# A change to a kernel

A Trainium2 kernel in raw Bass. Each change is traced through the code before it is run; then its result is given, and at the end why.

## The inputs

From the reference program:

~~~python
D_MODEL = 1024
BATCH = 1
SEQ = 2048
DEPTH = 1
DEC_BATCH = 1
DEC_SEQ = 64
PAST_LEN = 512
CHUNK = 64
N_BAND_PAST = 8
BAND_PAST = N_BAND_PAST * CHUNK
N_HEADS_A = 8
HEAD_DIM = 64
D_ATTN = N_HEADS_A * HEAD_DIM
MAX_REL = 256
N_REL = 2 * MAX_REL + 1
D_RNN = 512
N_RNN_BLOCKS = 8
RNN_BLOCK = D_RNN // N_RNN_BLOCKS
CONV_W = 4
RG_C = 8.0
D_FF = 2816
FFN_CONV_W = 3
EPS = 1e-6
NEG_INF = -1e30
D_IN = 3 * D_ATTN + 2 * D_RNN + 2 * D_MODEL
SPLIT_POINTS = (D_ATTN, 2 * D_ATTN, 3 * D_ATTN, 3 * D_ATTN + D_RNN,
                3 * D_ATTN + 2 * D_RNN, 3 * D_ATTN + 2 * D_RNN + D_MODEL)
kernel_name = "hybrid_chunk_band_rglru_convffn_step"
~~~

The reference program's inputs, by name, type and shape:

~~~text
x_prompt: float32 [1, 2048, 1024]
x_sample: float32 [1, 64, 1024]
c_prompt: float32 [1, 1024]
c_sample: float32 [1, 1024]
cache_k: float32 [1, 1, 512, 8, 64]
cache_v: float32 [1, 1, 512, 8, 64]
state_rnn_conv: float32 [1, 1, 3, 512]
state_rnn_h: float32 [1, 1, 512]
state_ffn_conv: float32 [1, 1, 2, 5632]
mod_mix_w: float32 [1, 1024, 3072]
mod_mix_b: float32 [1, 3072]
norm_mix_g: float32 [1, 1024]
w_in: float32 [1, 1024, 4608]
rel_bias_table: float32 [1, 513, 8]
rnn_conv_w: float32 [1, 4, 512]
rnn_conv_b: float32 [1, 512]
rnn_gate_a_w: float32 [1, 8, 64, 64]
rnn_gate_a_b: float32 [1, 512]
rnn_gate_x_w: float32 [1, 8, 64, 64]
rnn_gate_x_b: float32 [1, 512]
rnn_lambda: float32 [1, 512]
w_branch: float32 [1, 1024, 1024]
w_out: float32 [1, 1024, 1024]
mod_ffn_w: float32 [1, 1024, 3072]
mod_ffn_b: float32 [1, 3072]
norm_ffn_g: float32 [1, 1024]
ffn_up_w: float32 [1, 1024, 5632]
ffn_conv_w: float32 [1, 3, 5632]
ffn_conv_b: float32 [1, 5632]
ffn_down_w: float32 [1, 2816, 1024]
final_norm_g: float32 [1024]
~~~

## The kernel

This version passes the check below. Parts that the changes do not touch are left out, as marked.

~~~python
from contextlib import ExitStack
import concourse.bass as bass
from concourse import mybir
ALU = mybir.AluOpType
ACT = mybir.ActivationFunctionType
F32 = mybir.dt.float32
F16 = mybir.dt.float16
ds = bass.ds
P = 128
D = 1024
KT = D // P
TP, TS = 2048, 64
# ... lines 13 to 15 left out
NJ = 4
# ... lines 17 to 23 left out
CS = 1.0 / (WS * XS)
MASKED = 1e30
ARENA = 53200
TH, CE, NE, CF = T // 2, 176, 6, 352
WSF, XS2 = 64.0, 2.0
CSF = 1.0 / (WSF * XS2)
# ... lines 30 to 41 left out
def build(nc, a):
    ctx = ExitStack()
    with ctx:
        def sem(name):
            return ctx.enter_context(nc.semaphore(name))
        arena = ctx.enter_context(nc.sbuf_tensor("arena", [P, ARENA], F32))
        ps = ctx.enter_context(nc.psum_tensor("ps", [P, 8, 512], F32))
# ... lines 49 to 74 left out
        modraw, at = carve(at, 64)
# ... lines 76 to 81 left out
        def at_(o, n, dt=F32):
            return carve(HB + o, n, dt)[0]
        hTc = at_(0, 7 * 4 * 2 * TH, F16).rearrange("p (c k s t) -> p c k s t", c=7, k=4, s=2)
        mw = at_(0, 16 * D).rearrange("p (f k m) -> p f k m", f=16, k=KT)
# ... lines 86 to 101 left out
        praw = [at_(37888, D), at_(38912, D)]
# ... lines 103 to 108 left out
            return [at_(b + o, n, dt) for b in (0, 33792)]
        qs = [v.rearrange("p (h t) -> p h t", h=2) for v in of_set(0, 2 * T, F16)]
        khh = [v.rearrange("p (h t) -> p h t", h=2) for v in of_set(2112, 2 * KEYS, F16)]
        kll = [v.rearrange("p (h t) -> p h t", h=2) for v in of_set(4736, 2 * KEYS, F16)]
        vv = [v.rearrange("p (i d) -> p i d", d=P) for v in of_set(7360, 21 * P)]
        bias = [v.rearrange("p (h n) -> p h n", h=2) for v in of_set(10048, 2 * BAND)]
        craw = at_(12544, PAST)
        mixT = at_(16896, KT * 2 * T, F16).rearrange("p (k s t) -> p k s t", k=KT, s=2)
        pr = at_(45120, 2 * BAND).rearrange("p (h n) -> p h n", h=2)
        pt = at_(46400, 2 * BAND).rearrange("p (h n) -> p h n", h=2)
        osb = at_(47680, P)
        mark, least, sm, rs = (at_(47808 + 2 * i, 2) for i in range(4))
# ... lines 121 to 129 stand in the diff
        mstage = at_(43008, 2 * T, F16).rearrange("p (s t) -> p s t", s=2)
        sig = at_(45120, 4 * 512).rearrange("p (b g t) -> p b g t", b=2, g=2)
        mrg = at_(47168, 2 * 512).rearrange("p (b t) -> p b t", b=2)
        wo_raw = [at_((33792, 41984)[m % 2], D).rearrange("p (k m) -> p k m", k=KT) for m in range(KT)]
        mT01 = [at_(o, 8 * 2 * CE, F16).rearrange("p (k s t) -> p k s t", k=KT, s=2) for o in (34816, 14080)]
        def e_bank(u):
            return u if u < 8 else (0, 1, 2, 3, 6, 7)[(u - 8) % 6]
        xb = [at_(29568 + 1408 * b, 8 * CE).rearrange("p (k t) -> p k t", k=KT) for b in range(2)]
        sq = at_(32384, 8 * CE).rearrange("p (k t) -> p k t", k=KT)
        tsum = at_(33792, 4 * 4 * CE).rearrange("p (c k t) -> p c k t", c=4, k=4)
        wo = [at_((36864, 48192, 49216, 50240, 37888, 38912, 39936, 40960)[m], 2 * D, F16)
              .rearrange("p (k s m) -> p k s m", k=KT, s=2) for m in range(KT)]
# ... lines 142 to 144 left out
        fraw = [at_(41984, D), at_(29568, D)]
# ... lines 146 to 163 left out
        q_d = nc.dram_tensor("queries", (NJ, P, 2, T), F16, kind="Internal").ap()
        k_d = nc.dram_tensor("keys", (NJ, P, 2, T), F16, kind="Internal").ap()
        v_d = nc.dram_tensor("values", (NT + 1, P, 512), F32, kind="Internal").ap()
        th_d = nc.dram_tensor("gates", (KT, P, 2, T), F32, kind="Internal").ap()
        rnn_d = nc.dram_tensor("recurrent_outputs", (NJ, P, 2, T), F16, kind="Internal").ap()
# ... lines 169 to 177 left out
        dmw_loaded = xr_loaded[0:2]
# ... lines 179 to 236 left out
        kc_ready = sem("kc_ready")
# ... lines 238 to 245 left out
        o_ready = sem("o_ready")
        ot_filled = sem("ot_filled")
        ot_hi = sem("ot_hi")
        ot_ready = sem("ot_ready")
        d_loaded, th_loaded = mw_loaded[0:2], mw_loaded[2:4]
        mix_loaded = sem("mix_loaded")
        d_hi = sem("d_hi")
        d_split = sem("d_split")
        d_filled = sem("d_filled")
        d_dve = sem("d_dve")
        d_step = sem("d_step")
        d_mhi = sem("d_mhi")
        d_mlo = sem("d_mlo")
        m_stored = sem("m_stored")
# ... lines 260 to 266 stand in the diff
        mt_last = sem("mt_last")
        mt_loaded = [sem(f"mt_loaded{i}") for i in range(2)]
        res_loaded = [sem(f"res_loaded{i}") for i in range(2)]
        x1_stored = [sem(f"x1_stored{i}") for i in range(2)]
        e_filled = sem("e_filled")
        e_x1 = sem("e_x1")
        norm_sq = sem("norm_sq")
        e_tree = sem("e_tree")
        norm_ss = sem("norm_ss")
        norm_std = sem("norm_std")
        norm_rs = sem("norm_rs")
        e_h = sem("e_h")
        e_mod = sem("e_mod")
# ... lines 280 to 337 left out
        def keep_above_zero(engine, s, n):
            if not isinstance(n, int) or n > 0:
                engine.wait_ge(s, n)
# ... lines 341 to 347 left out
                self.sample = self.p == NT
                self.rows = TS if self.sample else P
                self.q0 = P * self.p
                self.w = PAST + TS if self.sample else min(BAND, P * (self.p + 1))
                self.k0 = TP if self.sample else max(0, self.p - 4) * P
                self.v0 = NT if self.sample else max(0, self.p - 4)
                self.b0 = 0 if self.sample else BAND - self.w
                self.tile = u // 2
        NU = NUNIT * NJ
        def wide(n):
            return sum(Unit(k).w > 512 for k in range(n))
        A_ORDER, B_ORDER = (0, 1, 7, 5), (3, 4, 2, 6)
        N_SEQ = [("A", 0)] + [t for p in range(1, NE) for t in (("A", p), ("B", p - 1))] + [("B", NE - 1)]
# ... lines 361 to 372 stand in the diff
        VST = [value_stores(NT), value_stores(NT - 1)]
        @block.sync
        def _(sp):
            def column_group(e):
                sp.dma_start(xr[e % NX], a["x_cols"][:, :, e % 2, CE * (e // 2):CE * (e // 2) + CE]
                             .rearrange("k p t -> p k t")).then_inc(xr_loaded[e % NX], 16)
            sp.dma_start(par, a["params"]).then_inc(par_loaded, 16)
            sp.dma_start(tab[0:8, :], a["rel_table"]).then_inc(tab_loaded, 16)
            column_group(0)
            column_group(1)
            for g in range(4):
                if g == 3:
                    sp.dma_start(wv_raw, a["w_v"]).then_inc(wv_loaded, 16)
# ... lines 386 to 468 left out
            def heads_in(j):
                b = j % 2
                s = at_loaded[b]
                for g, half in enumerate((slice(0, 64), slice(64, 128))):
                    for h in range(2):
                        sp.dma_start(qs[b][half, h, :], q_d[j, 64 * h:64 * h + 64, (h + g) % 2]).then_inc(s, 16)
                    for to, part in ((khh[b], 0), (kll[b], 1)):
                        for t0, t1, k0 in ((0, TP, 0), (TP, T, TP + PAST)):
                            sp.dma_start(to[half, :, k0:k0 + t1 - t0],
                                         k_d[j, :, part, t0:t1].rearrange("(h p) t -> p h t", p=64)).then_inc(s, 16)
                sp.dma_start(vv[b][:, 0:NT, :], v_d[0:NT, :, P * j:P * j + P].rearrange("i p d -> p i d")).then_inc(s, 16)
                sp.dma_start(vv[b][0:TS, NT + 4, :], v_d[NT, 0:TS, P * j:P * j + P]).then_inc(s, 16)
                sp.dma_start(vv[b][:, NT:NT + 4, :], a["cache_v"][:, :, j, :].rearrange("c p d -> p c d")).then_inc(s, 16)
                sp.dma_start(bias[b], band_d[:, 2 * j:2 * j + 2, :]).then_inc(bias_loaded, 16)
            def cached_keys(j):
                if j:
                    sp.wait_ge(kc_ready, j)
                sp.dma_start(craw, a["cache_kT"][j]).then_inc(kc_loaded, 16)
            def later_tile(n):
# ... lines 488 to 494 stand in the diff
            sp.wait_ge(k_stored, 32 * NJ)
            for i in range(2):
                sp.wait_ge(v_stored[i], 16 * VST[i])
            sp.wait_ge(band_stored, 16)
            heads_in(0)
            sp.wait_ge(p_filled, p_done(NR - 1, 6, 2))
            for s in range(2):
                sp.dma_start(crowv[:, s, :], a["c"][s:s + 1, :].to_broadcast([P, D])).then_inc(crow_loaded, 16)
            later_tile(0)
            cached_keys(0)
            gate_row(NR - 1, 0)
            gate_row(NR - 1, 1)
            sp.wait_ge(kf_stored, 32 * NJ)
            sp.wait_ge(th_stored[0], 32 * KT)
            sp.wait_ge(th_stored[1], 32 * KT)
            sp.wait_ge(rnn_stored, 112 * NJ)
            later_tile(1)
# ... lines 512 to 517 left out
            for j in range(NJ):
                if j == NJ - 1:
                    for k in range(NJ):
                        sp.dma_start(mixT[:, NJ + k], rnn_d[k]).then_inc(mix_loaded, 16)
                    sp.wait_ge(o_filled, NUNIT * (NJ - 1))
                    merge_tile(0)
                    merge_tile(1)
                if j + 1 < NJ:
# ... lines 526 to 529 left out
                for n in range(ADA_SP[j], ADA_SP[j + 1]):
                    later_tile(n)
            sp.dma_start(a["rnn_hold"], hold_conv).then_inc(hold_stored, 16)
            def out_tile(m):
                if m >= 2:
                    sp.wait_ge(e_split, m - 1)
                sp.dma_start(wo_raw[m], a["w_out"][m]).then_inc(e_loaded[m % 2], 16)
            def merged_tile(to, e, k0, k1, s):
                p, h = e // 2, e % 2
                sp.dma_start(to[:, k0:k1], merged_d[:, k0:k1, :, h, CE * p:CE * p + CE])\
                    .then_inc(s, 16)
            def x_tile(e):
                p, h = e // 2, e % 2
                sp.dma_start(xb[h], a["x_cols"][:, :, h, CE * p:CE * p + CE].rearrange("k p t -> p k t"))\
                    .then_inc(res_loaded[h], 16)
            sp.wait_ge(ot_ready, (NT + 1) * NJ)
# ... lines 546 to 553 stand in the diff
                    if m + 2 < KT:
                        out_tile(m + 2)
# ... lines 556 to 562 stand in the diff
            x_tile(1)
            sp.wait_ge(e_split, KT)
            sp.wait_ge(m_stored, 64 * KT)
            sp.wait_ge(mt_last, 2)
            for e in range(2 * NE):
                p, h = e // 2, e % 2
                if e + 2 < 2 * NE:
                    sp.wait_ge(e_filled, 8 * e + (8 if e >= 2 else 1))
                    merged_tile(mTe[h], e + 2, 0, KT, mt_loaded[h])
                if e == 2 * NE - 2:
                    sp.wait_ge(e_filled, 8 * e + 8)
                    sp.dma_start(fraw[0], a["w_up"][0].rearrange("p k m -> p (k m)")).then_inc(p_loaded[0], 16)
                sp.wait_ge(e_x1, 8 * e + 8)
# ... lines 576 to 660 left out
        def _(pool):
# ... lines 662 to 676 left out
                pool.wait_ge(n_mod, 2 * p + 2)
                if p:
                    pool.wait_ge(n_lo, N_COUNT[p - 1, 6])
                pool.tensor_tensor(tsum0[:, 0], tb[0], xa, ALU.subtract).then_inc(n_sum, 1)
                pool.tensor_tensor(tsum0[:, 1], tb[1], tb[0], ALU.subtract).then_inc(n_sum, 1)
                pool.wait_ge(n_sum, 4 * p + 1)
                pool.tensor_tensor(tsum0[:, 2], tb[1], tsum0[:, 0], ALU.subtract).then_inc(n_sum, 1)
                pool.wait_ge(n_sum, 4 * p + 3)
                pool.tensor_tensor(tsum0[:, 3], tsum0[:, 2], xz, ALU.subtract).then_inc(n_sum, 1)
            for p in range(NE):
                block_sums0(p)
            def cached_halves(j):
# ... lines 689 to 695 stand in the diff
                for h in range(2):
                    own, other = slice(64 * h, 64 * h + 64), slice(64 - 64 * h, 128 - 64 * h)
                    pool.wait_ge(kc_hi, 4 * j + 2)
                    pool.tensor_copy(khh[b][other, h, cols], khh[b][own, h, cols])
                    pool.tensor_tensor(kll[b][own, h, cols], craw[own], khh[b][own, h, cols], ALU.subtract).then_inc(kc_hi, 1)
                pool.wait_ge(kc_hi, 4 * j + 4)
                for h in range(2):
# ... lines 703 to 731 stand in the diff
                if p:
                    pool.wait_ge(e_lo, 7 * p)
                pool.tensor_tensor(tsum[:, 0], tb[0], xa, ALU.subtract).then_inc(e_sum, 1)
                pool.tensor_tensor(tsum[:, 1], tb[1], tb[0], ALU.subtract).then_inc(e_sum, 1)
                pool.wait_ge(e_sum, 4 * p + 1)
                pool.tensor_tensor(tsum[:, 2], tb[1], tsum[:, 0], ALU.subtract).then_inc(e_sum, 1)
                pool.wait_ge(e_sum, 4 * p + 3)
                pool.tensor_tensor(tsum[:, 3], tsum[:, 2], xz, ALU.subtract).then_inc(e_sum, 1)
            for p in range(NE):
                block_sums(p)
        @block.scalar
        def _(act):
# ... lines 744 to 753 left out
            def root0(e):
                act.wait_ge(n_ss, e + 1)
                act.activation(nstd, ps[:, 1 + e % 2, 0:CE], ACT.Sqrt, scale=1.0 / D, bias=epsc).then_inc(n_std, 1)
            def modulate0(e):
# ... lines 758 to 761 left out
                for k in range(KT):
                    for src, t0, t1 in ((0, 0, CE if e < 2 * NE - 2 else CE - 32), (1, CE - 32, CE)):
                        if src == 0 or e >= 2 * NE - 2:
                            ins = act.activation(x[:, k, t0:t1], x[:, k, t0:t1], ACT.Identity,
                                                 scale=coefv[:, 0, 0, src, k:k + 1], bias=coefv[:, 0, 1, src, k:k + 1])
                ins.then_inc(n_mod, 1)
# ... lines 768 to 772 left out
            def part_of0(c, s, p):
                cols = slice(CE * p, CE * p + CE)
                return h12[:, :, s, cols] if c == 7 else hTc[:, c, :, s, cols]
# ... lines 776 to 851 left out
            def copy(r, i, q):
                act.wait_ge(p_filled, p_done(r, (0, 2, 3, 4)[i], q))
                if i in (0, 2):
                    keep_above_zero(act, p_c22, 3 * r)
                if i == 1:
                    keep_above_zero(act, p_ev, 6 * r - 2 + q)
# ... lines 858 to 861 left out
            def c21(r, q):
                kind, j = kind_of(r), r // 4
                act.wait_ge(p_filled, p_done(r, 6, q))
                if q == 0:
                    if kind == RECUR:
                        keep_above_zero(act, k_stored, 32 * j)
# ... lines 868 to 870 left out
                    else:
                        keep_above_zero(act, th_stored[1], 32 * (2 * j + (r % 4 == 2)))
# ... lines 873 to 875 left out
                if q < 2:
                    ins = act.activation(row[:, o + CF * q:o + CF * q + CF], bank[:, 0:CF], fn, scale=scale)
                else:
                    act.activation(row[:, o + 2 * CF:o + 1024], bank[:, 0:320], fn, scale=scale)
                    ins = act.activation(row[:, o + TP + 3:o + TP + 35], bank[:, 320:CF], fn, scale=scale)
                ins.then_inc(p_c21, 1)
# ... lines 882 to 903 left out
            def pads(j):
                keep_above_zero(act, q_stored, 32 * j)
# ... lines 906 to 910 left out
            def tap(j, s):
# ... lines 912 to 914 left out
                keep_above_zero(act, x_prod, n - 1)
                act.activation(bufX[s % 2][:, 0:w], rowA[:, t0:t0 + w], ACT.Identity, scale=col("cw", 4 * j),
                               bias=col("cb", j)).then_inc(x_tap, 1)
            def gates(j, s):
# ... lines 919 to 921 left out
                cols = rowA[:, t0:t0 + w]
                act.activation(cols, ps[:, 4, 0:w], ACT.Tanh, scale=0.5, bias=half_bias(0, j)).then_inc(x_act, 1)
                act.wait_ge(x_gate, 2 * n + 2)
                keep_above_zero(act, x_d2, 3 * (n - 1))
                act.activation(bufI[s % 2][:, 0:w], ps[:, 5, 0:w], ACT.Tanh, scale=0.5, bias=half_bias(1, j)).then_inc(x_act, 1)
                act.wait_ge(x_act, 4 * n + 1)
                keep_above_zero(act, x_d2, 3 * n - 2)
                act.activation(bufT[:, 0:w], cols, ACT.Tanh, scale=half_bias(2, j), bias=half_bias(2, j)).then_inc(x_act, 1)
                act.activation(cols, cols, ACT.Exp, scale=half_bias(3, j), bias=half_bias(3, j)).then_inc(x_act, 1)
# ... lines 931 to 934 left out
            def rnn_hi(j, s):
                n, (t0, w) = NS * j + s, chunk(s)
                act.wait_ge(x_prod, n + 1)
                keep_above_zero(act, rnn_stored, 112 * j + 16 * s)
# ... lines 939 to 1021 left out
                               bias=least[0:x.rows, x.h:x.h + 1], accum_out=sm[0:x.rows, x.h:x.h + 1]).then_inc(p_ready, 1)
            def probs(x):
                act.wait_ge(t_filled, x.u + 1)
                m = min(4, (x.w + P - 1) // P)
                act.activation(pt[:, x.h, 0:m * P], ps[:, 4, 0:m * P], ACT.Copy).then_inc(t_act, 1)
            def out_hi(x):
                act.wait_ge(ot_filled, x.tile + 1)
                act.activation(mixT[:, x.j, 0, x.q0:x.q0 + x.rows], ps[:, 7, 0:x.rows], ACT.Copy, scale=XS).then_inc(ot_hi, 1)
            def merge_hi(f):
                act.wait_ge(d_loaded[f % 2], 16 * (f // 2) + 32)
                if f >= 2:
                    act.wait_ge(d_filled, 10 * (f - 1))
                act.activation(dsp[f % 2][:, 0], dst[f % 2], ACT.Copy, scale=WS).then_inc(d_hi, 1)
# ... lines 1035 to 1046 stand in the diff
                    g, b = 5 * f + n, (5 * f + n) % 2
                    if n == 0 and f:
                        act.wait_ge(m_stored, 64 * f)
                    act.wait_ge(d_step, g + 1)
                    act.activation(mstage[:, 0, t:t + w], mrg[:, b, 0:w], ACT.Copy, scale=0.5 / WS).then_inc(d_mhi, 1)
                    if n == 1 and f + 1 < KT:
                        merge_hi(f + 1)
                    if n >= 2:
                        for k in OUT_SPLITS[f][n - 2:n - 1]:
                            out_hi_part(k)
                    if f == KT - 1 and n == 1:
                        last_tile_part(0, 0)
                    if f == KT - 1 and n == 3:
# ... lines 1060 to 1066 left out
            for g in range(NU + 3):
# ... lines 1068 to 1073 left out
                if g == 4:
                    act.wait_ge(crow_loaded, 32)
                    act.wait_ge(th_stored[0], 32 * KT)
                    act.wait_ge(rnn_stored, 112 * NJ)
                    act.activation(crow_th, crow, ACT.Tanh, scale=0.5).then_inc(crow_sig, 1)
# ... lines 1079 to 1087 left out
            def root(e):
                act.wait_ge(norm_ss, e + 1)
                act.activation(estd, ps[:, 4 + e % 2, 0:CE], ACT.Sqrt, scale=1.0 / D, bias=epsc).then_inc(norm_std, 1)
            def modulate2(e, n):
# ... lines 1092 to 1094 left out
                for k in (2 * n, 2 * n + 1):
                    for src, t0, t1 in ((0, 0, CE if e < 2 * NE - 2 else CE - 32), (1, CE - 32, CE)):
                        if src == 0 or e >= 2 * NE - 2:
                            ins = act.activation(h[:, k, t0:t1], h[:, k, t0:t1], ACT.Identity,
                                                 scale=coefv[:, 1, 0, src, k:k + 1], bias=coefv[:, 1, 1, src, k:k + 1])
                if n == 1 or n == 3:
                    ins.then_inc(e_mod, 1)
# ... lines 1102 to 1136 left out
            act.sem_inc(f_c21, 3)
            act.sem_inc(h_stored, 64)
# ... lines 1139 to 1157 left out
            def pads(f):
                for s, u in ((0, uval), (1, ugate)):
                    state = col("fstate", 0, 88).rearrange("p (f c) -> p f c", c=2)[:, ds(f + NF * s, 1), :]
                    ins = act.activation(u[:, TP + 2:TP + 4].rearrange("p (a c) -> p a c", a=1), state, ACT.Copy)
                ins.then_inc(f_pad, 1)
# ... lines 1163 to 1294 left out
            def root2(c):
                act.wait_ge(norm_ss, 2 * NE + c + 1)
                act.activation(gstd, ps[:, 6 + c % 2, 0:CF], ACT.Sqrt, scale=1.0 / D, bias=epsc).then_inc(norm_std, 1)
# ... lines 1298 to 1308 left out
        def _(dve):
            done = [0]
            def chain(ins):
                done[0] += 1
                ins.then_inc(dve_seq, 1)
                dve.wait_ge(dve_seq, done[0])
# ... lines 1315 to 1322 left out
            chain(dve.tensor_scalar(s1, z, 2.0, None, ALU.add))
            chain(dve.reciprocal(s2, s1))
            chain(dve.tensor_tensor(s1, z, s2, ALU.mult))
            chain(dve.tensor_tensor(s2, s1, s1, ALU.mult))
            chain(dve.tensor_scalar(acc, s2, 1 / 17.0, 1 / 15.0, ALU.mult, ALU.add))
            for k in (13, 11, 9, 7, 5, 3, 1):
                chain(dve.tensor_tensor(acc, acc, s2, ALU.mult))
                chain(dve.tensor_scalar(acc, acc, 1.0 / k, None, ALU.add))
            chain(dve.scalar_tensor_tensor(lp, acc, 2.0, s1, ALU.mult, ALU.mult))
            chain(dve.tensor_scalar(acc, col("lam", 0, 4), -1.0, 0.0, ALU.mult, ALU.max))
            chain(dve.tensor_tensor(lp, lp, acc, ALU.add))
# ... lines 1334 to 1337 left out
            def coefficients(m):
                g = col("g_mix" if m == 0 else "g_ffn", 0, KT)
                for s in range(2):
                    chain(dve.scalar_tensor_tensor(coefv[:, m, 0, s], modv[:, m, KT:2 * KT, s], 1.0, g,
                                                   ALU.add, ALU.mult))
                    chain(dve.tensor_scalar(coefv[:, m, 0, s], coefv[:, m, 0, s], XS2, None, ALU.mult))
                    chain(dve.tensor_scalar(coefv[:, m, 1, s], modv[:, m, 0:KT, s], XS2, None, ALU.mult))
            def rows_of(src, m, f0, n):
                c = COLS["mod_b"] + 24 * m + f0
                for s in range(2):
                    ins = dve.tensor_tensor(modv[:, m, f0:f0 + n, s], src.rearrange("p (f s) -> p f s", s=2)[:, :, s],
                                            par[:, c:c + n], ALU.add)
                return ins
            def tree0(e):
                dve.wait_ge(n_sq, e + 1)
                for k, w in enumerate((4, 2, 1)):
                    if k:
                        dve.wait_ge(n_tree, 3 * e + k)
                    dve.tensor_tensor(sq0[:, 0:w], sq0[:, 0:w], sq0[:, w:2 * w], ALU.add).then_inc(n_tree, 1)
            def normed0(e):
                dve.wait_ge(n_std, e + 1)
                chain(dve.reciprocal(nrstd, nstd))
# ... lines 1360 to 1366 left out
            def part_of0(c, s, p):
                cols = slice(CE * p, CE * p + CE)
                return h12[:, :, s, cols] if c == 7 else hTc[:, c, :, s, cols]
# ... lines 1370 to 1372 left out
            def sample_columns():
                dve.wait_ge(n_lo, N_COUNT[NE - 1, 5])
                dve.wait_ge(n_ss, 2 * NE)
                for h in range(2):
                    for c, k0 in (((0, 0), (1, 4)), ((7, 0), (5, 4)))[h]:
                        src = h12[:, :, :, TH - 32:TH] if c == 7 else hTc[:, c, :, :, TH - 32:TH]
                        for s in range(2):
                            ins = dve.tensor_copy(hsmp[:, k0:k0 + 4, s, 32 * h:32 * h + 32], src[:, :, s])
                ins.then_inc(smp_ready, 1)
# ... lines 1382 to 1387 left out
            chain(rows_of(ps[:, 0, 0:32], 0, 0, 16))
            coefficients(0)
            dve.sem_inc(coef_ready, 1)
# ... lines 1391 to 1417 left out
            def proj_sums(r):
# ... lines 1419 to 1424 left out
                dve.tensor_tensor(s1, a21, a22, ALU.add).then_inc(p_sum, 1)
# ... lines 1426 to 1434 left out
            def p_block(r, which, q):
                kind, j = kind_of(r), r // 4
                if q == 0 and which == 0:
                    if kind == RECUR:
                        keep_above_zero(dve, q_stored, 32 * j)
                    elif r % 4 == 3:
                        dve.wait_ge(qk_lo, 2 * j + 1)
                    else:
                        keep_above_zero(dve, th_stored[0], 32 * (2 * j + (r % 4 == 2)))
                if q == 0 and which == 2:
                    if kind == RECUR:
                        keep_above_zero(dve, k_stored, 32 * j)
# ... lines 1447 to 1449 left out
                    else:
                        keep_above_zero(dve, th_stored[1], 32 * (2 * j + (r % 4 == 2)))
# ... lines 1452 to 1462 left out
                half = 0 if which == 0 else 1
                at0 = o + 1024 * half + CF * q
                pieces = ((0, CF, at0),) if q < 2 else ((0, 320, at0), (320, CF, o + TP + 3 + 32 * half))
                for t0, t1, to in pieces:
                    w = t1 - t0
                    if which == 0:
                        ins = dve.scalar_tensor_tensor(row[:, to:to + w], ps[:, 3 + q, t0:t1], CSF, pcp[0][q][:, t0:t1],
                                                       ALU.mult, ALU.add)
                    elif which == 1:
                        ins = dve.scalar_tensor_tensor(row[:, to:to + w], ps[:, (6, 7, 3)[q], t0:t1], CSF,
                                                       pcp[1][q][:, t0:t1], ALU.mult, ALU.add)
                    else:
                        ins = dve.tensor_tensor(row[:, to:to + w], pcp[0][q][:, t0:t1], pcp[2][q][:, t0:t1], ALU.add)
                ins.then_inc(p_c22 if which == 2 else p_ev, 1)
# ... lines 1477 to 1483 left out
            def conv(j, s):
# ... lines 1485 to 1490 left out
                for i in range(1, 4):
                    if i > 1:
                        dve.wait_ge(x_conv, 3 * n + i - 1)
                    dve.scalar_tensor_tensor(x, rowA[:, t0 + i:t0 + i + w], col("cw", 4 * j + i), x, ALU.mult, ALU.add)\
                        .then_inc(x_conv, 1)
            def recur1(j, s):
# ... lines 1497 to 1499 left out
                dve.scalar_tensor_tensor(i_, i_, 1.0, bufX[s % 2][:, 0:w], ALU.add, ALU.mult).then_inc(x_d1, 1)
                dve.wait_ge(x_act, 4 * n + 4)
                keep_above_zero(dve, x_lo, NS * j + (0, 0, 2, 3, 4, 5)[s])
                dve.tensor_tensor(bufR[:, 0:w], a_, a_, ALU.mult).then_inc(x_d1, 1)
                dve.wait_ge(x_d1, 3 * n + 2)
                dve.scalar_tensor_tensor(bufT[:, 0:w], bufR[:, 0:w], 1.0, bufT[:, 0:w], ALU.add, ALU.mult).then_inc(x_d1, 1)
            def recur2(j, s):
# ... lines 1507 to 1513 left out
                if s < NS - 1:
                    dve.tensor_tensor_scan(x[:, 0:w], a_, i_[:, 0:w], start, ALU.mult, ALU.add).then_inc(x_d2, 1)
                    dve.wait_ge(x_d2, 3 * n + 2)
                    dve.tensor_copy(last_state, x[:, w - 1:w]).then_inc(x_d2, 1)
                else:
                    m, o = TP - t0, TP + 3 - t0
                    dve.tensor_tensor_scan(x[:, 0:m], a_[:, 0:m], i_[:, 0:m], start, ALU.mult, ALU.add)
                    dve.tensor_tensor_scan(x[:, o:w], a_[:, o:w], i_[:, o:w], col("h0", j), ALU.mult, ALU.add).then_inc(x_d2, 1)
# ... lines 1522 to 1524 left out
            def rnn_product(j, s):
                n, (t0, w) = NS * j + s, chunk(s)
                dve.wait_ge(g_gelu, j + 1)
                keep_above_zero(dve, x_lo, n)
# ... lines 1529 to 1531 left out
                for c0, c1 in pieces:
                    ins = dve.tensor_tensor(bufR[:, c0:c1], x[:, c0:c1], rowG[:, t0 + c0:t0 + c1], ALU.mult)
                ins.then_inc(x_prod, 1)
# ... lines 1535 to 1539 left out
            for r in range(NR):
# ... lines 1541 to 1591 left out
                    recur1(j, 3)
                    conv(j, 4)
                if i == 2:
                    rnn_lo(j, 5)
                if r + 1 < NR:
                    proj_lo(r + 1, 4)
                for q in range(3):
                    p_block(r, 1, q)
                if i == 0:
                    recur1(j, 1)
                if i == 1:
                    recur2(j, 3)
                    rnn_product(j, 3)
# ... lines 1605 to 1617 stand in the diff
                dve.memset(bias[b][0:64, :, BAND - 64:BAND], MASKED)
                chain(dve.memset(bias[b][64:128, :, 0:64], MASKED))
            def scores(x):
                h, rows, w = x.h, x.rows, x.w
                dve.wait_ge(s_filled, x.u + 1)
                keep_above_zero(dve, t_filled, x.u - 1)
                if w > 512:
                    src = ps[0:rows, 2 * h:2 * h + 2, :].rearrange("p b n -> p (b n)")[:, 0:w]
                else:
                    src = ps[0:rows, 2 * h, 0:w]
                dve.memset(mark[:, h:h + 1], 0.0)
                dve.tensor_tensor_reduce(pr[0:rows, h, 0:w], src, bias[x.b][0:rows, h, x.b0:x.b0 + w], 1.0, 3.0e38,
                                         ALU.add, ALU.min, least[0:rows, h:h + 1]).then_inc(s_added, 1)
            def probs(x):
                h = x.h
                keep_above_zero(dve, o_ready, x.u - 1)
# ... lines 1634 to 1639 left out
            def out_n(x):
# ... lines 1641 to 1643 left out
                if h == 0:
                    keep_above_zero(dve, ot_filled, x.tile)
                dve.tensor_scalar(osb[0:rows, 64 * h:64 * h + 64], ps[0:rows, 6, 64 * h:64 * h + 64],
                                  rs[0:rows, h:h + 1], None, ALU.mult).then_inc(o_ready, 1)
            def out_lo(x):
                t = slice(x.q0, x.q0 + x.rows)
# ... lines 1650 to 1665 left out
            def merge(f):
                for n, (t, w) in enumerate(BLOCKS):
# ... lines 1668 to 1671 left out
                        dve.wait_ge(d_step, g - 1)
                    for m in (1, 0):
                        dve.wait_ge(d_filled, 2 * g + 2 - m)
                        dve.scalar_tensor_tensor(sig[:, b, m, 0:w], th[f % 2][:, m, t:t + w], 1.0,
                                                 ps[:, 2 * (g % 4) + m, 0:w], ALU.add, ALU.mult).then_inc(d_dve, 1)
                    dve.wait_ge(d_dve, 2 * g + 2)
                    if g >= 2:
                        dve.wait_ge(d_mhi, g - 1)
                        dve.wait_ge(d_mlo, g - 1)
                    dve.tensor_tensor(mrg[:, b, 0:w], sig[:, b, 0, 0:w], sig[:, b, 1, 0:w], ALU.add)\
                        .then_inc(d_step, 1)
                    if g:
# ... lines 1684 to 1700 stand in the diff
                for m in range(2):
                    for s in range(2):
                        ins = dve.tensor_scalar(gcolv[:, m, s], modv[:, m, 16:24, s], CS, None, ALU.mult)
                chain(ins)
            mask(0)
            for g in range(NU + 3):
                if g < NU:
                    scores(Unit(g))
                if 0 < g <= NU:
                    probs(Unit(g - 1))
                if 1 < g <= NU + 1:
                    out_n(Unit(g - 2))
                if g % 2 == 0 and g >= 4:
                    out_lo(Unit(g - 4))
                if g % NUNIT == 20 and g // NUNIT + 1 < NJ:
                    mask(g // NUNIT + 1)
                if g == 6:
                    dve.wait_ge(crow_sig, 1)
# ... lines 1719 to 1724 stand in the diff
                merge(f)
            merged_lo(5 * KT - 1)
            def x_new(e, m):
                h = e % 2
                dve.wait_ge(e_filled, 8 * e + m + 1)
                if m == 0:
                    dve.wait_ge(res_loaded[h], 16 * (e // 2) + 16)
                for src, t0, t1 in ((0, 0, CE if e < 2 * NE - 2 else CE - 32), (1, CE - 32, CE)):
                    if src == 0 or e >= 2 * NE - 2:
                        bank = e_bank(8 * e + m)
                        ins = dve.scalar_tensor_tensor(xb[h][:, m, t0:t1], ps[:, bank, t0:t1], gcolv[:, 0, src, m:m + 1],
                                                       xb[h][:, m, t0:t1], ALU.mult, ALU.add)
                ins.then_inc(e_x1, 1)
            def tree(e):
# ... lines 1739 to 1741 left out
                dve.tensor_tensor(sq[:, 0:4], sq[:, 0:4], sq[:, 4:8], ALU.add).then_inc(e_tree, 1)
                dve.wait_ge(e_tree, 3 * e + 1)
                dve.tensor_tensor(sq[:, 0:2], sq[:, 0:2], sq[:, 2:4], ALU.add).then_inc(e_tree, 1)
                dve.wait_ge(e_tree, 3 * e + 2)
                dve.tensor_tensor(eacc, sq[:, 0], sq[:, 1], ALU.add).then_inc(e_tree, 1)
# ... lines 1747 to 1787 left out
            def weight_sums(f):
# ... lines 1789 to 1792 left out
                dve.tensor_tensor(s1, a21, a22, ALU.add).then_inc(p_sum, 1)
# ... lines 1794 to 1798 left out
            def block(f, which, q):
# ... lines 1800 to 1808 left out
                for t0, t1, to in pieces:
# ... lines 1810 to 1812 left out
                    if which == 0:
                        ins = dve.scalar_tensor_tensor(uval[:, oa:oa + w], ps[:, 3 + q, t0:t1], CSF, fcp[0][q][:, t0:t1],
                                                       ALU.mult, ALU.add)
                    elif which == 1:
                        ins = dve.scalar_tensor_tensor(uval[:, ob:ob + w], ps[:, bank_of(5, q), t0:t1], CSF,
                                                       fcp[1][q][:, t0:t1], ALU.mult, ALU.add)
                    else:
                        ins = dve.tensor_tensor(ugate[:, ob:ob + w], fcp[0][q][:, t0:t1], fcp[2][q][:, t0:t1], ALU.add)
                ins.then_inc(f_c22 if which == 2 else f_ev, 1)
            def ffn_conv(f, s):
# ... lines 1823 to 1827 left out
                dve.scalar_tensor_tensor(out, u[:, 1:1 + LF], tap(1), out, ALU.mult, ALU.add).then_inc(f_conv, 1)
# ... lines 1829 to 1831 left out
                dve.scalar_tensor_tensor(out, u[:, 2:2 + LF], tap(2), out, ALU.mult, ALU.add).then_inc(f_conv, 1)
# ... lines 1833 to 1848 left out
            dve.sem_inc(f_ev, 6)
# ... lines 1850 to 1918 left out
            def y_new(c, m):
# ... lines 1920 to 1923 left out
                for src, t0, t1 in ((0, 0, CF if c % 3 < 2 else CF - 32), (1, CF - 32, CF)):
                    if src == 0 or c % 3 == 2:
                        ins = dve.scalar_tensor_tensor(y[:, m, t0:t1], bank[:, t0:t1], gcolv[:, 1, src, m:m + 1],
                                                       y[:, m, t0:t1], ALU.mult, ALU.add)
                ins.then_inc(g_ev, 1)
            def add_square(c, m):
# ... lines 1930 to 1935 left out
                else:
                    dve.wait_ge(g_acc, u)
                    dve.tensor_tensor(gacc, gacc, gsq[m % 2], ALU.add).then_inc(g_acc, 1)
# ... lines 1939 to 1963 left out
        def _(pe):
# ... lines 1965 to 1990 left out
            def value_tile(n):
# ... lines 1992 to 1995 left out
                for k in range(KT):
                    for m, (wp, hp) in enumerate(PASSES):
                        if i == NT:
                            tokens = hsmp[:, k, hp, :]
                        else:
                            c, cols = ((0, 1), (7, 5))[i // 8][k // 4], slice(P * (i % 8), P * (i % 8) + P)
                            tokens = h12[:, k % 4, hp, cols] if c == 7 else hTc[:, c, k % 4, hp, cols]
# ... lines 2003 to 2025 left out
            def proj_product(r, c, q):
                cols = slice(CF * q, CF * q + CF)
# ... lines 2028 to 2031 left out
                if c == 0:
                    keep_above_zero(pe, p_c21, 3 * (r - 1) + q + 1)
                if c == 1 and q == 0:
                    keep_above_zero(pe, p_ev, 6 * r)
# ... lines 2036 to 2045 left out
                passes(ps[:, bank, 0:CF], fsp0[:, c], hTc[:, c, :, :, cols], 0, 4, 4, c in (0, 1, 3), True,
                       p_filled, c != 1)
            def gate_products(j, s):
# ... lines 2049 to 2053 left out
                keep_above_zero(pe, x_act, 4 * n - 2)
# ... lines 2055 to 2065 left out
            def scores(x):
                if x.i == 0:
                    pe.wait_ge(at_loaded[x.b], 240 * (x.j // 2) + 240)
                if x.sample:
                    pe.wait_ge(kc_ready, x.j + 1)
                keep_above_zero(pe, s_added, x.u - 1)
# ... lines 2072 to 2079 left out
            def probs(x):
                pe.wait_ge(p_ready, x.u + 1)
                keep_above_zero(pe, t_act, x.u)
                keep_above_zero(pe, t_dve, wide(x.u))
# ... lines 2084 to 2088 left out
            def outs(x):
                pe.wait_ge(t_act, x.u + 1)
                keep_above_zero(pe, t_dve, wide(x.u + 1))
                keep_above_zero(pe, o_ready, x.u)
# ... lines 2093 to 2099 left out
            def out_t(x):
                pe.wait_ge(o_ready, 2 * x.tile + 2)
                keep_above_zero(pe, ot_ready, x.tile)
# ... lines 2103 to 2109 left out
            def merge_product(g, m):
                f, (t, w) = g // 5, BLOCKS[g % 5]
                keep_above_zero(pe, d_dve, 2 * g - 6)
                product(ps[:, 2 * (g % 4) + m, 0:w], w, 4 * m, 4 * m + 4, dsp[f % 2], t)
            for g in range(-1, NU + 3):
                if g + 1 < NU:
                    scores(Unit(g + 1))
                if g == NU + 2:
                    pe.wait_ge(mix_loaded, 16 * NJ)
# ... lines 2119 to 2127 left out
            pe.wait_ge(ot_ready, (NT + 1) * NJ)
# ... lines 2129 to 2155 left out
            def block_product(f, c, q):
                cols = slice(CF * q, CF * q + CF)
# ... lines 2158 to 2167 left out
                passes(ps[:, bank_of(c, q), 0:CF], fsp[:, c], hTc[:, c, :, :, cols], 0, 4, 4, c in (0, 1, 3), True,
# ... lines 2169 to 2217 left out
_IN = [("params", (P, NPAR)), ("rel_table", (8, 513)), ("w_mod", (16, P, KT, P)), ("w_mod_rest", (32, P, D)), ("c", (2, D)),
       ("w_v", (P, KT, 512)), ("w_proj", (2 * NR, P, KT, P)), ("cache_kT", (NJ, P, PAST)), ("cache_v", (4, P, NJ, P)),
       ("w_rgate", (NJ, P, 2, P)), ("w_branch", (KT, P, KT, P)), ("w_out", (KT, P, KT, P)), ("w_up", (2 * NF, P, KT, P)),
       ("w_down", (KT, P, NF, P)), ("x_cols", (KT, P, 2, TH))]
_OUT = [("k_prompt", (NJ, P, PAST)), ("k_sample", (NJ, P, TS)), ("v_prompt", (4, P, NJ, P)),
        ("v_sample", (TS, NJ, P)), ("rnn_hold", (P, 32)), ("y", (KT, P, 2, TH)),
# ... lines 2224 to 2226 left out
    for name, shape in _IN:
        a[name] = nc.dram_tensor(f"in_{name}", shape, F32, kind="ExternalInput").ap()
    for name, shape in _OUT:
        a[name] = nc.dram_tensor(f"out_{name}", shape, F32, kind="ExternalOutput").ap()
    return a
def lay_out(i):
# ... lines 2233 to 2236 left out
    def cols(v):
# ... lines 2238 to 2241 left out
    par = [cols(c), cols(i["mod_mix_b"][0]), cols(i["mod_ffn_b"][0]), cols(i["norm_mix_g"][0]),
           cols(i["norm_ffn_g"][0]), cols(i["rnn_conv_w"][0]), cols(i["rnn_conv_b"][0]), cols(i["rnn_gate_a_b"][0]),
           cols(i["rnn_gate_x_b"][0]), cols(i["rnn_lambda"][0]), cols(i["state_rnn_h"][0, 0]),
           cols(i["state_rnn_conv"][0, 0]), cols(i["ffn_conv_w"][0]), cols(i["ffn_conv_b"][0]),
           cols(i["state_ffn_conv"][0, 0]), cols(i["final_norm_g"])]
    xp, xs = i["x_prompt"][0], i["x_sample"][0]
    x_cols = np.concatenate([xp[0:1024], xs[0:32], xp[1024:2048], xs[32:64]]).T
    gate_w = np.zeros((NJ, P, 2, P), np.float32)
# ... lines 2250 to 2253 left out
    return {
# ... lines 2255 to 2257 left out
        "w_mod": tiles(i["mod_mix_w"][0][:, 0:2 * D]),
        "w_mod_rest": np.concatenate([i["mod_mix_w"][0][:, 2 * D:3 * D].T, i["mod_ffn_w"][0].T]).reshape(32, P, D),
        "w_v": np.ascontiguousarray(i["w_in"][0][:, 1024:1536].reshape(KT, P, 512).transpose(1, 0, 2)),
        "w_proj": tiles(i["w_in"][0])[[t for j in range(NJ) for t in (12 + j, 16 + j, 20 + 2 * j, 28 + 2 * j, j, 4 + j,
                                                                      21 + 2 * j, 29 + 2 * j)]],
        "cache_kT": np.ascontiguousarray(i["cache_k"].reshape(PAST, NJ, P).transpose(1, 2, 0)),
        "cache_v": np.ascontiguousarray(i["cache_v"].reshape(4, P, NJ, P)),
# ... lines 2265 to 2271 left out
def kernel(**inputs):
# ... lines 2273 to 2281 left out
    rnn = out["rnn_hold"].reshape(P, NJ, 8)
# ... lines 2283 to 2285 left out
    y = out["y"].transpose(2, 3, 0, 1).reshape(2, TH, D)
    return (np.concatenate([y[0, 0:1024], y[1, 0:1024]]).reshape(1, TP, D),
            np.concatenate([y[0, 1024:TH], y[1, 1024:TH]]).reshape(1, TS, D),
# ... lines 2289 to 2295 left out
~~~

## The check

Each version is built for the chip and then run in the instruction-level simulator with its race detector on. The run must end, and the outputs must be finite and agree with the reference within bounds. A version can fail by a data race, a semaphore race, a deadlock, NaN or inf, wrong values, a read of memory that it has not written, or a refusal by the build. The simulator fills memory that was never written with NaN and refuses most reads of bytes that still belong to an earlier tile.

## Change 1, to the kernel above

~~~diff
--- before.py
+++ after.py
@@ -121,9 +121,9 @@
         crow = at_(13056, 2 * D)
         crowv = crow.rearrange("p (s d) -> p s d", s=2)
         dmw = [at_(15104, D), at_(48192, D)]
-        djunk = at_(49216, 2 * D).rearrange("p (s d) -> p s d", s=2)
+        djunk = at_(49216, 512)
         crow_th = at_(49216, 2 * D)
-        dpart = at_(51264, 64 * 8).rearrange("p (n w) -> p n w", w=8)
+        dpart = at_(51264, 64 * 2).rearrange("p (n w) -> p n w", w=2)
         dst = [at_(D * i, D).rearrange("p (k m) -> p k m", k=KT) for i in range(2)]
         dsp = [at_(2 * D + D * i, 2 * D, F16).rearrange("p (h k m) -> p h k m", h=2, k=KT) for i in range(2)]
         th = [at_(4096 + 2 * T * i, 2 * T).rearrange("p (g t) -> p g t", g=2) for i in range(2)]
@@ -260,7 +260,6 @@
         crow_loaded = sem("crow_loaded")
         crow_sig = sem("crow_sig")
         ada_step = sem("ada_step")
-        dm_used = sem("dm_used")
         e_loaded = [sem(f"e_loaded{i}") for i in range(2)]
         e_whi = sem("e_whi")
         e_split = sem("e_split")
@@ -361,12 +360,8 @@
         N_COUNT = {(p, c): 4 * i + k + 1 for i, (lot, p) in enumerate(N_SEQ)
                    for k, c in enumerate(A_ORDER if lot == "A" else B_ORDER)}
         NORMS = ((2, 3), (4, 5), (6, 7), (8, 9), (10, 11), ())
-        ADA_POOL = 22
-        ADA_MERGE = (2, 2, 2, 2, 2, 0, 0, 0)
-        def ada_before(f):
-            return ADA_POOL + sum(ADA_MERGE[0:f])
-        ADA_SP = [2, 7, 12, 18, ADA_POOL] + [ada_before(f + 1) for f in range(KT)]
-        ADA_OPS = 9
+        NADA, ADA_FIRST = 32, 8
+        ADA_SP = [2, 8, 16, 24, NADA]
         OUT_SPLITS = ((), (), (), (0,), (1,), (2,), (3, 4, 5), (6, 7))
         def value_stores(n):
             return sum(1 + (V_ORDER[k] >= NT - 4) for k in range(n % 2, n + 1, 2))
@@ -488,7 +483,7 @@
                 if n == 1:
                     sp.wait_ge(th_stored[0], 32 * KT)
                 if n >= 2:
-                    sp.wait_ge(dm_used, n - 1)
+                    sp.wait_ge(ada_step, 4 * n - 4)
                 sp.dma_start(dmw[n % 2], a["w_mod_rest"][n]).then_inc(dmw_loaded[n % 2], 16)
             sp.wait_ge(p_filled, p_done(NR - 1, 2, 2))
             sp.wait_ge(q_stored, 32 * NJ)
@@ -546,8 +541,6 @@
             out_tile(0)
             out_tile(1)
             for f in range(KT):
-                for n in range(ADA_SP[NJ + f], ADA_SP[NJ + f + 1]):
-                    later_tile(n)
                 if f + 2 < KT:
                     merge_tile(f + 2)
                 for m in OUT_SPLITS[f]:
@@ -556,7 +549,7 @@
                 if f == KT - 1:
                     sp.wait_ge(m_stored, 64 * (KT - 1))
                     merged_tile(mT01[0], 0, 0, KT - 1, mt_loaded[0])
-                    sp.wait_ge(dm_used, 32)
+                    sp.wait_ge(ada_step, 4 * NADA)
                     merged_tile(mT01[1], 1, 0, KT - 1, mt_loaded[1])
             sp.wait_ge(d_filled, 10 * KT)
             x_tile(0)
@@ -689,7 +682,6 @@
                 b, cols = j % 2, slice(TP, TP + PAST)
                 pool.wait_ge(kc_loaded, 16 * j + 16)
                 keep_above_zero(pool, kc_ready, j)
-                keep_above_zero(pool, ada_step, ADA_OPS * 5 * (j - 1))
                 for h in range(2):
                     own = slice(64 * h, 64 * h + 64)
                     pool.tensor_copy(khh[b][own, h, cols], craw[own]).then_inc(kc_hi, 1)
@@ -703,29 +695,8 @@
                     own, other = slice(64 * h, 64 * h + 64), slice(64 - 64 * h, 128 - 64 * h)
                     ins = pool.tensor_copy(kll[b][other, h, cols], kll[b][own, h, cols])
                 ins.then_inc(kc_ready, 1)
-            def ada_tile(n):
-                pool.wait_ge(dmw_loaded[n % 2], 48 + 16 * (n // 2))
-                pool.wait_ge(kc_ready, min(NJ, 2 + n // 5))
-                if n == 0:
-                    pool.wait_ge(crow_sig, 3)
-                else:
-                    pool.wait_ge(ada_step, ADA_OPS * n)
-                pool.tensor_tensor(djunk[:, 0], dmw[n % 2], crowv[:, 0], ALU.mult).then_inc(ada_step, 1)
-                pool.tensor_tensor(djunk[:, 1], dmw[n % 2], crowv[:, 1], ALU.mult).then_inc(ada_step, 1)
-                step = ADA_OPS * n + 2
-                for w in (512, 256, 128, 64, 32, 16, 8):
-                    pool.wait_ge(ada_step, step)
-                    if w == 512:
-                        pool.sem_inc(dm_used, 1)
-                    out = djunk[:, :, 0:w] if w > 8 else dpart[:, 2 * n:2 * n + 2, :]
-                    pool.tensor_tensor(out, djunk[:, :, 0:w], djunk[:, :, w:2 * w], ALU.add).then_inc(ada_step, 1)
-                    step += 1
-            cached_halves(0)
-            cached_halves(1)
-            for n in range(ADA_POOL):
-                if n in (5, 10):
-                    cached_halves(1 + n // 5)
-                ada_tile(n)
+            for j in range(NJ):
+                cached_halves(j)
             def block_sums(p):
                 (xa, xz), tb = ((hbuf[0][:, 0:4], hbuf[0][:, 4:8]), (hbuf[1][:, 0:4], hbuf[1][:, 4:8]))
                 pool.wait_ge(e_mod, 4 * p + 4)
@@ -1035,12 +1006,12 @@
             def out_hi_part(k):
                 act.wait_ge(e_loaded[k % 2], 16 * (k // 2) + 16)
                 if k:
-                    act.wait_ge(dm_used, 32)
+                    act.wait_ge(ada_step, 4 * NADA)
                 act.activation(wo[k][:, :, 0, :], wo_raw[k], ACT.Copy, scale=WS).then_inc(e_whi, 1)
             def last_tile_part(e, t):
                 act.wait_ge(d_mlo, 5 * (KT - 1) + t // 512 + 1)
                 if e:
-                    act.wait_ge(dm_used, 32)
+                    act.wait_ge(ada_step, 4 * NADA)
                 act.activation(mT01[e][:, KT - 1], mstage[:, :, t:t + CE], ACT.Copy).then_inc(mt_last, 1)
             def merge(f):
                 for n, (t, w) in enumerate(BLOCKS):
@@ -1605,13 +1576,15 @@
                     rnn_lo(j, 3)
                 if i == 2:
                     q_lo(j)
-            def ada_tile(n):
-                dve.wait_ge(dmw_loaded[n % 2], 48 + 16 * (n // 2))
-                for s in range(2):
-                    ins = dve.tensor_tensor_reduce(djunk[:, s], dmw[n % 2], crowv[:, s, :], 1.0, 0.0, ALU.mult, ALU.add,
-                                                   modraw[:, 2 * n + s:2 * n + s + 1])
-                ins.then_inc(dm_used, 1)
-                dve.wait_ge(dm_used, n + 1)
+            def ada_part(k):
+                n, s, half = k // 4, k % 4 // 2, k % 2
+                cols = slice(512 * half, 512 * half + 512)
+                if k % 4 == 0:
+                    dve.wait_ge(dmw_loaded[n % 2], 48 + 16 * (n // 2))
+                keep_above_zero(dve, ada_step, k)
+                ins = dve.tensor_tensor_reduce(djunk, dmw[n % 2][:, cols], crowv[:, s, cols], 1.0, 0.0, ALU.mult, ALU.add,
+                                               dpart[:, 2 * n + s, half:half + 1])
+                ins.then_inc(ada_step, 1)
             def mask(j):
                 b = j % 2
                 dve.wait_ge(bias_loaded, 16 * j + 16)
@@ -1684,17 +1657,14 @@
                         merged_lo(g - 1)
                     if n == 1 and f + 1 < KT:
                         merge_lo(f + 1)
-                    if 1 <= n <= ADA_MERGE[f]:
-                        if f == 0 and n == 1:
-                            dve.wait_ge(ada_step, ADA_OPS * ADA_POOL)
-                        ada_tile(ada_before(f) + n - 1)
-                    if f == 5 and n == 3:
+                    if f == 2 and n == 3:
                         gate_columns()
                     if n >= 2:
                         for k in OUT_SPLITS[f][n - 2:n - 1]:
                             out_lo_part(k)
             def gate_columns():
-                chain(dve.tensor_reduce(modraw[:, 0:2 * ADA_POOL], dpart[:, 0:2 * ADA_POOL, :], mybir.AxisListType.X, ALU.add))
+                dve.wait_ge(ada_step, 4 * NADA)
+                chain(dve.tensor_reduce(modraw, dpart, mybir.AxisListType.X, ALU.add))
                 chain(rows_of(modraw[:, 0:16], 0, 16, 8))
                 chain(rows_of(modraw[:, 16:64], 1, 0, 24))
                 coefficients(1)
@@ -1719,6 +1689,8 @@
                     dve.scalar_tensor_tensor(crow, crow_th, 1.0, crow, ALU.add, ALU.mult).then_inc(crow_sig, 1)
                     dve.wait_ge(crow_sig, 2)
                     dve.tensor_scalar(crow, crow, 0.5, None, ALU.mult).then_inc(crow_sig, 1)
+                if ADA_FIRST <= g < ADA_FIRST + 4 * NADA:
+                    ada_part(g - ADA_FIRST)
                 if g == NU - 10:
                     merge_lo(0)
             for f in range(KT):
~~~

### Trace

1. Hunks in order.
- `djunk` shrinks to 512 words at 49216. `dpart` becomes [P, 64, 2] at 51264.
- Semaphore `dm_used` is deleted.
- `ADA_POOL`, `ADA_MERGE`, `ada_before` and `ADA_OPS` give way to `NADA=32`, `ADA_FIRST=8`, `ADA_SP=[2,8,16,24,32]`.
- `later_tile` waits on `ada_step >= 4n-4`. The tile loads in the SP merge loop go. The `mT01[1]` load waits on `4*NADA`.
- Pool: one `ada_step` wait and the whole `ada_tile` go; four `cached_halves` remain.
- ACT: `out_hi_part` and `last_tile_part` wait on `ada_step` 128.
- DVE: `ada_part(k)` replaces `ada_tile`; `gate_columns` moves to f=2, n=3, and reduces all of `dpart`; the attention loop calls `ada_part(g-8)`.

2. Does every part run? `tile = u // 2` and `ot_ready` reaching `(NT+1)*NJ` give 34 units per j with NT=16, so NU=136. The loop covers g=0..138. The calls cover g=8..135, hence k=0..127, and `ada_step` ends at 128. Every wait on 128 can be met.

3. Part indexing. k=0: n=0, s=0, half 0; k=1: half 1; k=2: s=1; k=127: n=31, s=1, half 1, column `dpart[:, 63, 1:2]`. Operands are `djunk` [P,512], `dmw[..][:, cols]` [P,512], `crowv[:, s, cols]` [P,512] and a [P,1] accumulator output, all fp32 in SBUF. The form is the old DVE call's with a narrower width, so it is legal on that engine.

4. Values. The reduce takes [P,64,2] over X into `modraw` [P,64]. Column 2n+s is the old order, and `rows_of` reads it with `s=2` innermost. Each column is the sum of two 512-element dots, which is the full 1024-element dot. All 128 `dpart` columns are written before the read, and `dve.wait_ge(ada_step, 4 * NADA)` orders it.

5. Slot reuse of `dmw`. Tile n-2 is parts 4(n-2)..4n-5, after which `ada_step` is 4n-4. `later_tile(n)` waits exactly that: n=2 waits 4, n=17 waits 64, n=31 waits 120. Only DVE now increments `ada_step`, in order. For loading, tile n waits `48 + 16*(n//2)`; the next load on the same semaphore cannot be issued before tile n is used, so no later load can fill the count. The base of 48 means 32 from column groups before tile 0, i.e. 12 groups over six slots; `NX` is in a left-out line, and no increment of that semaphore changed.

6. Is `crow` complete at k=0? Pool used to wait `crow_sig` 3; nothing printed now does. At g=6 DVE issues `tensor_scalar(crow, ..., 0.5)`, its third increment. The Trainium skill's VectorE page says the pipeline drain does not make a same-engine read after write safe without a semaphore or an intervening op. At g=8 `probs(Unit(7))` precedes `ada_part(0)` and contains `keep_above_zero(dve, o_ready, x.u - 1)`, a wait for 6. The sixth `o_ready` increment comes from `out_n(Unit(5))`, issued at g=7, after the `crow` write on the same engine. The PSUM page's statement that the VectorE queue is strict FIFO lets that later completion cover the `crow` write. The suspicion closes on the `o_ready` wait.

7. `djunk` over `crow_th`. ACT writes `crow_th` at its g=4, DVE reads it at g=6 and waits `crow_sig` 2 afterwards. The read is complete before g=8. Successive `djunk` writes are ordered by `keep_above_zero(dve, ada_step, k)`. For k=0 there is no predecessor.

8. Can DVE now stall in a cycle with SP? Formerly Pool consumed most tiles; now DVE blocks inside attention.
- Tile 1 is needed at g=12. SP first waits for th, kf and rnn stores, none of which needs attention; ACT waits for rnn stores already at g=4.
- Tile 2 is needed at g=16. SP issues it after the j=0 lookahead block (526-529 left out) and `ada_step` 4, reached at g=11. The lookahead must itself be issued by g=20, since `mask(1)` needs `bias_loaded` 32.
- j=0 ends with tile 7, waiting 24, reached at g=31. At j=1 the lookahead loads set 0, free after unit 33, whose output DVE consumes at g=35. Tile 8 waits 28 (g=35) and is needed at k=32, g=40.
- j=2: set 1 is free after unit 67, consumed at g=69. Tile 16 is needed at g=72.
- j=3: `sp.wait_ge(o_filled, 102)` is met by unit 101's product, which DVE needs at g=103. Tile 24 is needed at k=96, g=104, one step later. The margin is thin but there is no cycle, unless `merge_tile(0)` or `(1)` holds an unprinted wait on later DVE work; lines 512-517 are left out.

9. Head and mask loads behind tile loads. `heads_in(3)` follows tile 15, which waits 56 (g=63); it is needed for unit 102 and by `mask(3)` at g=88. `heads_in(2)` follows tile 7 (g=31); `mask(2)` is at g=54. Both are in time.

10. Pool's removed waits. `ada_step` 45 and 90 were Pool's own work. The write of `khh[0]` for j=2 still needs `kc_loaded` 48, from the third `craw` load. `cached_keys(j)` still waits `kc_ready` j before reloading `craw`. Is set 0 idle then? The SP placement is in the left-out lines and unchanged, and Pool's former `ada_step` waits never named PE's reads. `cached_halves(3)` finishes before PE's sample units of j=3 through `kc_ready` 4, so later overwrites of those bytes are behind PE.

11. Overwrites in the merge phase. `wo[1]` covers `dmw[1]` at 48192 and `wo[2]` covers `djunk` at 49216; `out_hi_part(k>=1)` waits 128. `mT01[1]` is 14080..15488, over `crow` and `dmw[0]`; both the SP load and `last_tile_part(1)` wait 128. `wo[0]` at 36864 touches none of these. `dpart` now ends at 51392, inside its old range.

12. `gate_columns` at f=2. Its inputs are ready and it writes `modraw`, `modv`, `coefv[:,1]` and `gcolv` through `chain`. The printed readers are `x_new`, `modulate2` and `y_new`, all after the merge loop. ACT's earlier reads use `coefv[:,0]`. Running earlier than f=5 takes nothing from the order.

13. Weighing. No certain fault appears. The riskiest new access is DVE's read of `crow` at g=8, closed by the `o_ready` wait in `probs`. The second is tile 24 at g=104, behind SP's wait on `o_filled` 102, which is met at g=103. The forecast is that the version passes, with residual risk in the left-out SP lines.

Verdict before the run: it passes the check (chance of passing: 83 in 100).

### Result

The version passed the check. It also gave the right result on a Trainium2 chip.

## Why change 1 passed

A near version failed with a data race:

~~~text
RaceCondition: Single-core race (core 0)
WRITE(arena) without proper synchronization with prior op WRITE(arena) which is DVE instruction #864, but this WRITE is only synchronized with DVE instructions through #862.
Prior Instruction I-6602 : DVE TENSOR_TENSOR_REDUCE wait:S[x_or_mod_weights_loaded0]>=48 out=[dt.float32@arena_set+50450:[[53200, 128], [1, 512]], dt.float32@arena_set+52498:[[53200, 128], [1, 1]]] in=[dt.float32@arena_set+16338:[[53200, 128], [1, 512]], dt.float32@arena_set+14290:[[53200, 128], [1, 512]], 0, 1] isa_opcode=174 verify=True op_name=TENSOR_TENSOR_REDUCE rd1_en=True subdim=0 shape=CustomDveShape.TTSS imm2=0.0 row=2 perf_max=0 stateful=False 
[cut]
~~~

From that version to this one (the hunks that bear on the fault; 5 others are left out):

~~~diff
--- before.py
+++ after.py
@@ -1582,8 +1582,8 @@
                 if k % 4 == 0:
                     dve.wait_ge(dmw_loaded[n % 2], 48 + 16 * (n // 2))
+                keep_above_zero(dve, ada_step, k)
                 ins = dve.tensor_tensor_reduce(djunk, dmw[n % 2][:, cols], crowv[:, s, cols], 1.0, 0.0, ALU.mult, ALU.add,
                                                dpart[:, 2 * n + s, half:half + 1])
-                if k % 4 == 3:
-                    ins.then_inc(dm_used, 1)
+                ins.then_inc(ada_step, 1)
             def mask(j):
                 b = j % 2
~~~

Each `ada_part(k)` writes its elementwise output to the same `djunk`, so part k+1 overwrites part k's destination. `keep_above_zero(dve, ada_step, k)` holds part k until all k earlier parts have completed.

The near version had no such wait and incremented `dm_used` only at `k % 4 == 3`. Its message names I-6602, a TENSOR_TENSOR_REDUCE writing arena words 50450 and 52498 and reading 16338 and 14290. Subtracting 1234 gives `djunk` 49216, `dpart` 51264, `dmw[0]` 15104 and `crow` 13056, so I-6602 is k=0. The second write is cut off and is likely k=1, the next write of `djunk`.

Before k=1, `probs(Unit(8))` waits for `o_ready` 7, which comes from `out_n(Unit(6))`, issued before k=0 in the same trip. That fits "only synchronized with DVE instructions through #862" against prior #864.

The rule comes from the message: two VectorE writes of the same bytes need a completion wait or an explicit drain between them. The VectorE page gives the related warning for a read after a write. Earlier, `dve.wait_ge(dm_used, n + 1)` separated tiles and each s had its own `djunk[:, s]`. Whether the near version harms a chip was not run.

The trace in hindsight. The forecast was right. Step 7 decided it: successive `djunk` writes are ordered by the `ada_step` wait, exactly what the near version lacked. Step 13 ranked the `crow` read first, and step 6 closes that soundly: `out_n(Unit(5))` gives the sixth `o_ready` at g=7.

Step 8 is false in "The lookahead must itself be issued by g=20": `later_tile(2)` stands behind it on SP and k=8 runs at g=16, so the bound is g=16. No stall follows.

The passing run settles, for the checker, the doubts left by unprinted lines: the SP placement in steps 8 and 10, and the six slots inferred in step 5. `NUNIT` 34 in step 2 was also inferred.

To carry over. When accumulating VectorE operations are split into parts that share one throwaway output, check that each part waits for the previous part's completion, even if nobody reads that output and waits for other work lie between.
